# A change to a kernel

A Trainium2 kernel in Tile. Each change is traced through the code before it is run; then its result is given, and at the end why.

## The inputs

From the reference program:

~~~python
D_MODEL = 1024
BATCH = 1
SEQ = 1024
DEPTH = 2
DEC_BATCH = 8
DEC_SEQ = 8
PAST_LEN = 8192
PAGE_SIZE = 128
N_EVEN = (DEPTH + 1) // 2
N_ODD = DEPTH // 2
CONV_W = 4
NORM_EPS = 1e-6
RWKV_HEADS = 8
RWKV_HD = 64
RWKV_W = RWKV_HEADS * RWKV_HD
DECAY_LORA = 64
AAA_LORA = 64
GATE_LORA = 128
RWKV_PROJ = 3 * RWKV_W + DECAY_LORA + AAA_LORA + GATE_LORA
RWKV_GN_EPS = 64e-5
GDN_HEADS = 4
GDN_HD = 128
GDN_W = GDN_HEADS * GDN_HD
GDN_QKV = 3 * GDN_W
GDN_PROJ = GDN_QKV + GDN_W + 2 * GDN_HEADS
GDN_CHUNK = 64
EVEN_PROJ = RWKV_PROJ + GDN_PROJ
MIX_W = RWKV_W + GDN_W
LRU_W = D_MODEL
LRU_HEADS = 8
LRU_BW = LRU_W // LRU_HEADS
LRU_C = 8.0
D_FF = 4 * D_MODEL
kernel_name = 'rwkv7_gdn_rglru_hybrid_step'
_first_inputs = setup_inputs
_narrow_inputs = setup_inputs
~~~

The reference program's inputs, by name, type and shape:

~~~text
x_prompt: float32 [1, 1024, 1024]
x_sample: float32 [8, 8, 1024]
state_rwkv: float32 [1, 8, 8, 64, 64]
state_rwkv_shift: float32 [1, 8, 1792]
state_gdn: float32 [1, 8, 4, 128, 128]
state_gdn_conv: float32 [1, 8, 3, 1536]
state_lru: float32 [1, 8, 1024]
state_lru_conv: float32 [1, 8, 3, 1024]
norm_mix: float32 [2, 1024]
norm_mlp: float32 [2, 1024]
norm_final: float32 [1024]
w_in_even: float32 [1, 1024, 3848]
w_out_even: float32 [1, 1024, 1024]
rwkv_mu: float32 [1, 1792]
rwkv_w0: float32 [1, 512]
rwkv_w2: float32 [1, 64, 512]
rwkv_a0: float32 [1, 512]
rwkv_a2: float32 [1, 64, 512]
rwkv_g2: float32 [1, 128, 512]
rwkv_k_k: float32 [1, 512]
rwkv_k_a: float32 [1, 512]
rwkv_r_k: float32 [1, 8, 64]
rwkv_ln_w: float32 [1, 512]
rwkv_ln_b: float32 [1, 512]
gdn_conv_w: float32 [1, 4, 1536]
gdn_A_log: float32 [1, 4]
gdn_dt_bias: float32 [1, 4]
gdn_norm_w: float32 [1, 128]
w_in_odd: float32 [1, 1024, 2048]
w_out_odd: float32 [1, 1024, 1024]
lru_conv_w: float32 [1, 4, 1024]
lru_conv_b: float32 [1, 1024]
lru_wa: float32 [1, 8, 128, 128]
lru_ba: float32 [1, 8, 128]
lru_wi: float32 [1, 8, 128, 128]
lru_bi: float32 [1, 8, 128]
lru_L: float32 [1, 8, 128]
mlp_up: float32 [2, 1024, 4096]
mlp_down: float32 [2, 4096, 1024]
~~~

## The kernel

This version passes the check below. Parts that the changes do not touch are left out, as marked.

~~~python
import math
from contextlib import ExitStack
from itertools import chain
import numpy as np
import concourse.bass as bass
import concourse.tile as tile
from concourse import mybir
F32 = mybir.dt.float32
F32R = mybir.dt.float32r
AF = mybir.ActivationFunctionType
ALU = mybir.AluOpType
AX = mybir.AxisListType
PSUM = bass.MemoryType.PSUM
DRAM = bass.MemoryType.DRAM
P = 128
# ... lines 16 to 30 left out
def const_layout():
# ... lines 32 to 35 left out
    parts = {
# ... lines 37 to 53 left out
        "sq": (j // 8 == np.arange(8)[None, :]),
# ... lines 55 to 68 left out
MIX = {"in": (14 * P, 1), "sq": (512, 1), "cs": (512, 1), "ee": (520, 1), "av": (512, 1), "kk": (512, 1),
       "bk": (1536, 1), "ga": (1024, 2), "lb": (256, 2), "tb": (256, 2), "rb": (256, 1), "tbtmp": (256, 1),
       "tinv": (512, 3), "qq": (512, 2), "lam": (32, 3), "sg": (P, 3), "ar": (1024, 3), "bonus": (512, 2),
       "uv": (1024, 3), "gr": (1024, 3), "bkt": (1024, 3), "r3": (512, 2), "xg": (512, 2), "s1": (256, 1),
       "yv": (512, 2), "d2": (512, 1), "gS": (512, 2), "gsm": (64, 4),
# ... lines 74 to 79 left out
class Kern:
    def __init__(self, tc, a, o, es, stop=None, dbg=None):
# ... lines 82 to 88 left out
        self.psc = pool("psc", 2, space=PSUM)
# ... lines 90 to 93 left out
        self.dr = pool("dr", space=DRAM)
# ... lines 95 to 100 left out
    def mt(self, tag, n=None):
        c, bufs = MIX[tag]
        bufs = self.more.get(tag, bufs)
        return self.ep.tile([P, c], F32, name=tag, bufs=bufs)[:, :n or c]
# ... lines 105 to 109 left out
    def c(self, k, rows=P):
        o, n = C1000[k]
        return self.ct[:rows, o:o + n] if o < NCONST else self.cg[:rows, o - NCONST:o - NCONST + n]
# ... lines 113 to 117 left out
    def tt(self, out, a, b, op):
        return self.nc.vector.tensor_tensor(out, a, b, op)
    def stt(self, out, a, s, b, op0, op1, **kw):
        return self.nc.vector.scalar_tensor_tensor(out, a, s, b, op0, op1, **kw)
    def mm(self, out, l, r, start=True, stop=True, **kw):
        return self.nc.tensor.matmul(out, l, r, start=start, stop=stop, **kw)
    def tr(self, out, in_, rows=P, base=0):
        return self.nc.tensor.transpose(out, in_, self.c("ident")[base:base + rows, base:base + rows])
    def bank(self, pool=None):
        return (pool or self.psa).tile([P, 512], F32, name="m")
    def setup(self):
        nc, a = self.nc, self.a
        self.et = self.cst.tile([P, 4], F32, name="et")
        for i, e in enumerate((1e-6, 64e-5, 1e-6, 0.0)):
            nc.vector.memset(self.et[:, i:i + 1], e)
        self.ct = self.cst.tile([P, NCONST], F32, name="ct")
        nv = sum(n for _, n in VEC)
        self.vt = self.cst.tile([P, nv + 96], F32, name="vt")
        self.voff = {}
    def setup_vec(self, vp):
        nc, a = self.nc, self.a
        nv = sum(n for _, n in VEC)
# ... lines 140 to 193 left out
    def wload(self, src, kt, f):
        return self.wsplit(self.wraw(src, kt, f), f)
    def wraw(self, src, kt, f):
        out = []
        step = min(kt, max(1, 512 // f))
        for k in range(0, kt, step):
            m = min(step, kt - k)
# ... lines 201 to 249 left out
    def norm(self, h, wname, l):
        xs = self.xtiles()
        self.rs = [None, None]
        for hf, (c0, n, _) in enumerate(HALVES):
            for _ in self.norm_half(hf, lambda f: h[f][:, c0:c0 + n], [x[hf] for x in xs], 8 * l, wname,
                                    self.mid(n), lambda c, m: self.mid(m), ((0, n),)):
                pass
        return xs
    def norm_half(self, hf, h, xs, i, wname, acc, tmp, parts):
        nc = self.nc
        c0, n, chs = HALVES[hf]
        for f in range(8):
# ... lines 262 to 267 left out
            else:
                for o, m in parts:
                    sq = tmp(o, m)
                    self.act(sq, src[:, o:o + m], AF.Square)
                    self.tt(acc[:, o:o + m], acc[:, o:o + m], sq, ALU.add)
            self.stt(lo, src, w, hi.bitcast(F32), ALU.mult, ALU.subtract)
            yield
# ... lines 275 to 285 left out
        for cc, m in chs:
            ps = self.bank()
            o = cc
            while o < cc + m:
# ... lines 290 to 293 left out
                self.mm(ps[:, o - cc:o - cc + k], r[:q, t:t + 1].to_broadcast([q, P]),
# ... lines 295 to 319 left out
    def norm_x(self, xi, h, xs):
# ... lines 321 to 323 left out
        for i, t in enumerate(ts):
# ... lines 325 to 331 left out
        for i, t in enumerate(ts):
# ... lines 333 to 336 left out
        pools = (self.psa, self.psc)
# ... lines 338 to 354 left out
    def ahead(self, f0, f1):
        nc = self.nc
        up = self.a["mlp_up"][0].rearrange("(k p) f -> p k f", p=P)
        for f in range(f0, f1):
            w = self.pre.pop(("up", f), None) or self.wload(up[:, :, f * P:(f + 1) * P], 8, P)
            out = self.mid(TA) if f >= AHEAD[1] else self.mt("fpo", TA)
            for c, m in CH[:2]:
                ps = self.dense(w, 0, P, self.xm, c, m)
                self.relu2(out[:, c:c + m], ps, c, m)
                yield
# ... lines 365 to 405 left out
    def mlp_down(self, l, h, mb):
        down = self.a["mlp_down"][l].rearrange("(k p) f -> p k f", p=P)
        for blk in range(8):
            mids = []
            for j in range(4):
                mh, ml = self.big(F32R), self.big(F32R)
                for c0, n, _ in HALVES:
# ... lines 413 to 422 left out
    def up_fast(self, es, l, h, mb, w_out, ys, xa):
# ... lines 424 to 428 left out
        sp = self.pool(es, "sq")
# ... lines 430 to 432 left out
        ops = [[{} for _ in range(4)] for _ in range(2)]
# ... lines 434 to 443 left out
        def places(half):
            if half == 0:
                for i in range(12):
                    yield [xq.tile([P, 288], F32R, name=f"xe{p}{i}", bufs=1) for p in "hl"]
                for x, y in self.xhalf(self.xpb, TA):
                    for o in (0, 288):
                        yield x[:, o:o + 288], y[:, o:o + 288]
            else:
                for i in chain(range(16, 28), (14, 15), range(14)):
                    x = pair(i)
                    yield x[:, :256], x[:, 256:]
        places = [places(0), places(1)]
        def factors(half):
            for c0, n in pairs[half]:
                acc = self.r(c0, n)
                for f in range(8):
                    src = h[f][:, c0:c0 + n]
                    sq = acc if f == 0 else tmp(n)
                    self.act(sq, src, AF.Square)
                    if f:
                        self.tt(acc, acc, sq, ALU.add)
# ... lines 465 to 475 left out
                for t in range(nt):
                    m = min(P, n - t * P)
                    self.mm(ps[:, t * P:t * P + m], r[:m, t:t + 1].to_broadcast([m, P]), self.c("ident", m)[:, :m])
                self.act(acc, ps[:, :n])
                yield
        def operands(half, ks):
            (a0, n), (b0, _) = pairs[half]
# ... lines 483 to 485 left out
            def part(x, scale=None):
                hi, lo = [t[:, :n] for t in next(places[half])]
# ... lines 488 to 493 left out
            for name in ("B11", "T2", "B21", "T3", "T1", "T4", "B22"):
                for k in ks:
# ... lines 496 to 520 left out
                    yield
        w_out = w_out.rearrange("(k p) f -> p k f", p=P)
        xs = list(zip(xa, xb))
        first = chain(*[operands(0, (k,)) for k in range(4)])
        second = chain(operands(1, (0,)), operands(1, (1,)), operands(1, (2, 3)))
        steps = lambda g, n: [None for _, _ in zip(range(n), g)]
# ... lines 527 to 535 left out
        for hf, (c0, n, chs) in enumerate(HALVES):
            for i, f in enumerate(order):
# ... lines 538 to 548 left out
        fac = chain(factors(0), factors(1))
        def weights(j):
            r11, r12 = self.wraw(up[:, :, 2 * j * P:(2 * j + 1) * P], 8, P)
            r21, r22 = self.wraw(up[:, :, (2 * j + 1) * P:(2 * j + 2) * P], 8, P)
            s1, s2 = [sp.tile([P, 512], F32, name="sw", bufs=2) for _ in range(2)]
            yield self.wsplit([r11], P)
            self.tt(s1, r21, r22, ALU.add)
            self.tt(s2, s1, r11, ALU.subtract)
            yield self.wsplit([s2], P)
            yield self.wsplit([r12], P)
            self.tt(r21, r11, r21, ALU.subtract)
            yield self.wsplit([r21], P)
            self.tt(s2, r12, s2, ALU.subtract)
            yield self.wsplit([s1], P)
            yield self.wsplit([r22], P)
            yield self.wsplit([s2], P)
# ... lines 565 to 570 left out
        def product(j, w, i, half):
            name, b, start = (("B11", "A", 1), ("T2", "B", 1), ("B21", "A", 0), ("T3", "B", 0), ("T1", "C", 1),
                              ("T4", "B", 0), ("B22", "C", 0))[i]
            (a0, n), (b0, _) = pairs[half]
            if start:
                banks[half][b] = self.bank({"A": self.psd, "B": self.psc, "C": self.psa}[b])
            ps = banks[half][b][:, :n]
            for k in range(4):
                (wh, wl), (xh, xl) = w[k], ops[half][k][name]
                for t, (l_, r_) in enumerate(((wh, xh), (wh, xl), (wl, xh))):
# ... lines 581 to 601 left out
        for i, w in enumerate(chain(weights(0), (None, None))):
# ... lines 603 to 612 left out
        for j in range(1, 16):
            for i, w in enumerate(weights(j)):
# ... lines 615 to 653 left out
    def lru(self, h):
        nc, a = self.nc, self.a
        xs = self.norm(h, "norm_mix", 1)
        ys_d = self.dr.tile([P, 8, T], F32, name="yl")
# ... lines 658 to 672 left out
        hh = {}
        def xb(u):
# ... lines 675 to 690 left out
            for c0, n in CHN:
                for g, (t, b) in enumerate(((tr_, "bah"), (ti, "bih"))):
# ... lines 693 to 764 left out
    def final(self, h, t):
# ... lines 766 to 771 left out
        for g, ps in enumerate(pss):
# ... lines 773 to 779 left out
        for g, ps in enumerate(pss):
# ... lines 781 to 785 left out
    def scratch(self, name, cols, zero):
        t = self.dr.tile([P, cols], F32, name=name)
# ... lines 788 to 790 left out
    def blockinv(self, nb, lb, put, get):
# ... lines 792 to 795 left out
        with self.tc.high_priority(PRI):
            for j in range(15):
                r = 15 - j
                tv = tmp[:nb, :r * (j + 1)].rearrange("p (i k) -> p i k", k=j + 1)
                self.tt(tv, lb[:nb, j, j + 1:16, None].to_broadcast([nb, r, j + 1]),
                        tb[:nb, j:j + 1, 0:j + 1].to_broadcast([nb, r, j + 1]), ALU.mult)
                self.tt(tb[:nb, j + 1:16, 0:j + 1], tb[:nb, j + 1:16, 0:j + 1], tv, ALU.subtract)
            nc.vector.tensor_copy(rb[:nb], tb[:nb].rearrange("p i k -> p k i"))
        put(1, tb)
        put(2, rb)
# ... lines 806 to 809 left out
    def tick(self, n=1):
        self.credit += n * self.rate
        while self.credit >= 1:
            self.credit -= 1
            next(self.fill, None)
    def drain(self):
        for _ in self.fill:
            pass
    def even(self):
        nc, a = self.nc, self.a
        self.win = a["w_in_even"][0].rearrange("(k p) f -> p k f", p=P)
        self.gd = self.dr.tile([P, 12, T], F32, name="gd")
        self.gz = self.dr.tile([P, 4, T], F32, name="gz")
        self.gb = self.dr.tile([8, T], F32, name="gb")
        self.rd = [self.dr.tile([P, 14, n], F32, name=f"rd{h}") for h, (_, n, _) in enumerate(HALVES)]
        self.rn = [self.dr.tile([8, n], F32, name=f"rn{h}") for h, (_, n, _) in enumerate(HALVES)]
        self.yg = self.dr.tile([P, 4, T], F32, name="yg")
        self.yr = self.dr.tile([P, 4, T], F32, name="yr")
        self.hp = self.dr.tile([P, 8, T], F32, name="hp")
        self.ma = self.dr.tile([P, AHEAD[2], TA], F32, name="ma")
# ... lines 830 to 844 left out
        with es, self.tc.tile_pool(name="xin", bufs=1, reuse_waits="tile") as xi, \
                self.tc.tile_pool(name="ph1", bufs=1, reuse_waits="tile") as p1:
# ... lines 847 to 849 left out
            self.load_x(xi)
            self.norm_x(xi, 0, xa)
            self.setup_vec(xi)
            for i, k in enumerate(("gdn_A_log", "gdn_dt_bias")):
                src = a[k]
                nc.sync.dma_start(self.ht[:, i, :], bass.AP(tensor=src.tensor, offset=src.offset, ap=[[0, P], [1, 4]]))
            self.rows_in(self.shl, a["state_rwkv_shift"].rearrange("a s d -> (a s) d"), 14, 8)
            g = self.shifted(0)
            for _ in range(6):
                next(g)
            self.norm_x(xi, 1, xb)
            for _ in g:
                pass
            self.gdn_bg()
            nc.gpsimd.dma_start(self.cg, a["consts"][:, NCONST:])
            self.rows_in(self.cvl, a["state_gdn_conv"].rearrange("a s j d -> (a s j) d"), 12, 24)
            for g in (self.delta_in(0), self.delta_z(0)):
                for _ in g:
                    pass
            z = p1.tile([P, 576], F32, name="z")
            nc.gpsimd.memset(z, 0.0)
            self.rscr = [[self.scratch(f"rs{i}{j}", 520, z if j else None) for j in range(3)] for i in range(3)]
            self.gscr = [[self.scratch(f"gs{i}{j}", 516, z if j else None) for j in range(3)] for i in range(2)]
        with self.tc.tile_pool(name="mix", bufs=1, reuse_waits="tile") as ep:
            self.ep, self.more = ep, {}
            W = self.rwkv_start()
            G = self.gdn_start(self.gdn_rates(sp))
            self.credit = 0
            self.fill, self.rate = self.shifted(1), SHIFT_RATE
            for stage in ORDER:
                if stage == "d":
                    self.drain()
                    self.rows_out(self.sho, 14, 9, [(0, 1, self.o["rwkv_shift_p"][0]),
                                                    (1, 9, self.o["rwkv_shift_s"][0])])
                    self.fill, self.rate = self.delta_in(1), DELTA_RATE
                elif stage == "z":
                    self.drain()
                    self.rows_out(self.cvo, 12, 27, [(0, 3, self.o["gdn_conv_p"][0, 0]),
                                                     (3, 27, self.o["gdn_conv_s"][0].rearrange("s j d -> (s j) d"))])
                    self.fill, self.rate = self.delta_z(1), Z_RATE
                elif stage == "o":
                    self.drain()
                    self.fill, self.rate = self.out_half(0), OUT_RATE
                elif stage == "u":
                    self.drain()
                    self.fill, self.rate = chain(self.up_start(), self.ahead(0, AHEAD[0])), UP_RATE
                elif stage[0] == "r":
                    self.rwkv(int(stage[1]), W)
# ... lines 898 to 906 stand in the diff
                                               [:, :, f * P:(f + 1) * P], 8, P)
        keep.close()
    def up_start(self):
        xs = self.xhalf(self.xpb, TA)
        self.rs = [None, None]
        for f, (_, lo) in enumerate(xs):
            self.nc.sync.dma_start(lo.bitcast(F32), self.hp[:, f, :TA])
        yield from self.norm_half(0, lambda f: xs[f][1].bitcast(F32), xs, 0, "norm_mlp", self.mt("fth", TA),
                                  lambda o, m: self.mt("fpp", m), CH[:2])
        self.xm = [(x, x) for x in xs]
    def shifted(self, h):
        nc = self.nc
        c0, n, chs = HALVES[h]
        ss = self.mt("fth", n)[:8]
        todo = []
        for t in self.order:
            pp = self.mt("fpp")
            px = None if h else self.mt("fps").rearrange("p (s t) -> p s t", s=8)[:, :, :9]
            out = self.mt("fpo", n)
            if h == 0:
                nc.gpsimd.memset(pp[:, 0:1], 0.0)
                nc.gpsimd.tensor_copy(px[:, :, 0], self.shl[:, t, :])
            else:
                nc.gpsimd.tensor_copy(pp[:, 0:1], self.edge[:, t:t + 1])
            w = self.pre.pop(t * P, None) or self.wload(self.win[:, :, t * P:(t + 1) * P], 8, P)
            for c, m in chs:
                self.evac(pp, px, 1, self.dense(w, 0, P, self.xs, c, m), c, m, c0, c0 + 512)
                while todo:
                    todo.pop(0)()
                    if t == 12 and not todo:
                        self.act(ss, ss, AF.Sqrt, bias=self.et[:8, 0:1])
                        nc.vector.reciprocal(ss, ss)
                        nc.sync.dma_start(self.rn[h], ss)
                if c < chs[-1][0]:
                    yield
            segs = [(out[:, :512], pp[:, 1:513], pp[:, :512])]
            if h == 0:
                nc.gpsimd.tensor_copy(self.edge[:, t:t + 1], pp[:, 512:513])
                nc.gpsimd.tensor_copy(self.sho[:, t, 1:9], px[:, :, 8])
                segs.append((out[:, 512:].rearrange("p (s t) -> p s t", t=8), px[:, :, 1:9], px[:, :, 0:8]))
            else:
                nc.gpsimd.tensor_copy(self.sho[:, t, 0:1], pp[:, 512:513])
            for dst, cur, prev in segs:
                self.act(dst, cur, AF.Copy, scale=self.v("omu", t))
                self.stt(dst, prev, self.v("rwkv_mu", t), dst, ALU.mult, ALU.add)
            nc.sync.dma_start(self.rd[h][:, t, :], out)
            if 4 <= t < 8:
                todo += [self.head_squares(t, c - c0, m, ss, out[:, c - c0:c - c0 + m]) for c, m in chs]
            yield
    def head_squares(self, t, o, m, ss, x):
        sq = self.mt("fpp", m)
        self.act(sq, x, AF.Square, scale=self.v("rwkv_k_k", t - 4))
        def add():
            ps = self.bank(self.psd)
            self.mm(ps[:8, :m], self.c("heads")[:, 8 * (t - 4):8 * (t - 3)], sq)
# ... lines 962 to 978 left out
    def delta_in(self, h):
# ... lines 980 to 983 left out
        for slot, t in enumerate((4, 5, 6, 7, 0, 1, 2, 3, 8, 9, 10, 11)):
# ... lines 985 to 993 left out
            for c, m in chs:
                self.evac(pp, px, 3, self.dense(w, 0, P, self.xs, c, m), c, m, c0, c0 + 512)
                if c < chs[-1][0]:
                    yield
# ... lines 998 to 1005 left out
            yield
    def delta_z(self, h):
        nc = self.nc
        c0, n, chs = HALVES[h]
        for hd in range(4):
            w = self.wload(self.win[:, :, (26 + hd) * P:(27 + hd) * P], 8, P)
            out = self.mt("fpo", n)
            for c, m in chs:
                self.act(out[:, c - c0:c - c0 + m], self.dense(w, 0, P, self.xs, c, m), AF.Copy, scale=0.5)
                if c < chs[-1][0]:
                    yield
            self.silu(out)
            nc.sync.dma_start(self.gz[:, hd, c0:c0 + n], out)
            yield
    def out_half(self, h):
# ... lines 1021 to 1024 left out
        else:
            xs = [self.ep.tile([P, 1024], F32R, name="xo", tag=t, bufs=MIX[t][1]) for t in ("ar", "uv", "gr", "bkt") * 2]
# ... lines 1027 to 1033 left out
        for f in range(8):
# ... lines 1035 to 1042 left out
            for c, m in chs:
# ... lines 1044 to 1049 left out
                if c < chs[-1][0]:
                    yield
            nc.sync.dma_start(self.hp[:, f, c0:c0 + n], xe)
            yield
    def gdn_rates(self, sp):
# ... lines 1055 to 1060 left out
        for bs, (c0, n, _) in zip(((0, 1, 2, 3, 8), (4, 5, 6, 7)), HALVES):
# ... lines 1062 to 1075 left out
        self.tt(tmp, bt[:, :, 4:8], ht[:, 1:2, :].to_broadcast([P, 9, 4]), ALU.add)
        self.softplus(flat(gg), flat(tmp), 36)
        self.stt(gg, gg, -1.0, ht[:, 0:1, :].to_broadcast([P, 9, 4]), ALU.mult, ALU.mult)
# ... lines 1079 to 1093 left out
        self.tt(gms, gg[:64, 8, :, None].to_broadcast([64, 4, 8]),
                self.c("sq", 64)[:, None, :].to_broadcast([64, 4, 8]), ALU.mult)
        ps = self.bank()
        self.mm(ps[:, :32], self.c("ones", 64), gms.rearrange("p h s -> p (h s)"))
        egs = sp.tile([P, 4, 8], F32, name="egs", bufs=1)
        self.act(egs, ps[:, :32].rearrange("p (h s) -> p h s", s=8), AF.Exp)
        nc.vector.tensor_scalar(negc, egc, -1.0, None, op0=ALU.mult)
        return dict(beta=beta, gg=gg, gc=gc, egc=egc, edl=edl, egl=egl, egs=egs, negc=negc)
# ... lines 1102 to 1106 left out
    def gdn(self, b, X):
        R = self.gdn_block(X["n"], b, X)
# ... lines 1109 to 1118 left out
    def gdn_block(self, n, b, X):
# ... lines 1120 to 1123 left out
        G = self.mt("ar", 8 * m).rearrange("p (a t) -> p a t", a=8)
        nc.sync.dma_start(G, self.gd[:, 0:8, c0:c0 + m])
        V = self.mt("sq", 4 * m).rearrange("p (a t) -> p a t", a=4)
# ... lines 1127 to 1129 left out
        kv = self.mt("uv")
        kt, vk = h4(kv[:, :512]), h4(kv[:, 512:])
# ... lines 1132 to 1134 left out
        nq = self.mt("bkt")
        nt, o1 = h4(nq[:, :512]), h4(nq[:, 512:])
        qr = self.mt("gr")
        qk, r3 = h4(qr[:, :512]), h4(qr[:, 512:])
        for i in range(2):
            p = self.bank()
            for hd in range(4):
                self.tr(p[:m, hd * P:(hd + 1) * P], G[:, 4 * i + hd, :])
            if i == 0:
                self.act(kt[:m], h4(p[:m]))
# ... lines 1145 to 1153 left out
        for hd in range(4):
            self.tr(pv[:m, hd * P:(hd + 1) * P], V[:, hd, :])
        self.tt(vk[:m], h4(pv[:m]), iq[:m, 0:4, None].to_broadcast([m, 4, P]), ALU.mult)
        dd = h4(self.mt("cs"))
        pg = self.bank()
        for hd in range(4):
            self.mm(pg[:m, hd * m:(hd + 1) * m], X["gg"][:m, b, hd:hd + 1].to_broadcast([m, m]),
                    self.c("uts" if samp else "ut", m)[:, :m])
        for hd in range(4):
# ... lines 1163 to 1165 left out
        for i in range(2):
            gv = self.bank()[:m, :4 * m].rearrange("p (h a i) -> p h a i", h=2, a=2)
            for h in range(2):
                hd = 2 * i + h
                self.mm(gv[:, h], G[:, hd, :], G[:, hd:hd + 5:4, :])
# ... lines 1171 to 1185 left out
        def put(i, src):
            nc.sync.dma_start(scr[i](0, blocks), src[:nb])
# ... lines 1188 to 1191 left out
        t, r = self.blockinv(nb, lb, put, get)
# ... lines 1193 to 1195 left out
        else:
# ... lines 1197 to 1201 left out
            for lev, mk in enumerate(("g1", "g2", "g3")):
                q = h4(self.mt("qq"))
                self.tt(q, prod(nt, t), self.c(mk)[:, None, :].to_broadcast([P, 4, P]), ALU.mult)
# ... lines 1205 to 1209 left out
        return dict(m=m, c0=c0, G=G, kt=kt, vk=vk, rq=rq, w=w, qk=qk, r=r, o1=o1, v1=nt, sm=sm)
    def gdn_mid(self, b, R, X, p1, p2):
        nc = self.nc
        m, w = R["m"], R["w"]
        h4 = lambda x: x.rearrange("p (h d) -> p h d", h=4)
        bc = lambda x: x[:, :, None].to_broadcast([m, 4, P])
        x = h4(self.mt("d2"))
        for hd in range(4):
            self.stt(x[:m, hd], p1[:m, hd * P:(hd + 1) * P], X["negc"][:m, b, hd:hd + 1], R["vk"][:m, hd],
                     ALU.mult, ALU.add)
        o1, v1 = R["o1"], R["v1"]
        for hd in range(4):
            self.act(o1[:m, hd], p2[:m, hd * P:(hd + 1) * P], AF.Copy, scale=X["egc"][:m, b, hd:hd + 1])
        pu = self.bank(self.psc)
        for hd in range(4):
            self.mm(pu[:m, hd * P:(hd + 1) * P], R["r"][:m, hd, :m], x[:m, hd])
        self.tt(x[:m], h4(pu[:m]), bc(w[:m, 1]), ALU.mult)
        for hd in range(4):
            self.act(v1[:m, hd], pu[:m, hd * P:(hd + 1) * P], AF.Copy, scale=w[:m, 0, hd:hd + 1])
        return x
    def gdn_chain(self, b, R, X, S):
        nc = self.nc
        G = R["G"]
        p1, p2 = self.bank(self.psc), self.bank(self.psc)
        for hd in range(4):
            self.mm(p1[:, hd * P:(hd + 1) * P], G[:, hd, :], S[:, hd, :])
        for hd in range(4):
            self.mm(p2[:, hd * P:(hd + 1) * P], G[:, 4 + hd, :], S[:, hd, :])
        sn = self.mt("gS").rearrange("p (h d) -> p h d", h=4)
        for hd in range(4):
            self.act(sn[:, hd], S[:, hd], AF.Copy, scale=X["egl"][:, b, hd:hd + 1])
        v2 = self.gdn_mid(b, R, X, p1, p2)
        p3 = self.bank(self.psc)
        for hd in range(4):
            self.mm(p3[:, hd * P:(hd + 1) * P], R["kt"][:, hd, :], v2[:, hd, :])
        self.tt(sn, sn, p3.rearrange("p (h d) -> p h d", h=4), ALU.add)
        return sn
    def gdn_sample(self, R, X):
        nc, a = self.nc, self.a
        G, m = R["G"], R["m"]
        sts = []
        for hd, tag in enumerate(("ar", "uv", "gr", "bkt")):
            sts.append(self.mt(tag).rearrange("p (s v) -> p s v", s=8))
            nc.gpsimd.dma_start(sts[hd], a["state_gdn"][0, :, hd].rearrange("s k v -> k s v"))
        p1, p2 = self.bank(self.psc), self.bank(self.psc)
        for hd in range(4):
            fv = self.bank(self.psp)[:, :P].rearrange("p (a t) -> p a t", a=2)
            for s in range(8):
                self.mm(fv[:, :, s * 8:(s + 1) * 8], sts[hd][:, s, :], G[:, hd:hd + 5:4, s * 8:(s + 1) * 8])
            fs = self.mt("s1", 128).rearrange("p (a t) -> p a t", a=2)
            nc.vector.tensor_copy(fs, fv)
# ... lines 1261 to 1277 stand in the diff
        h4 = lambda x: x.rearrange("p (h d) -> p h d", h=4)
        p4 = self.bank(self.psp)
        for hd in range(4):
            self.mm(p4[:m, hd * P:(hd + 1) * P], R["qk"][:m, hd, :m], R["v1"][:m, hd])
        ot = R["o1"]
        Z = self.mt("yv", 4 * m).rearrange("p (a t) -> p a t", a=4)
        nc.sync.dma_start(Z, self.gz[:, :, R["c0"]:R["c0"] + m])
        self.tt(ot[:m], ot[:m], h4(p4[:m]), ALU.add)
        so = R["sm"][:, 32:36]
        for hd in range(4):
            self.act(p4[:m, hd * P:(hd + 1) * P], ot[:m, hd], AF.Square, accum_out=so[:m, hd:hd + 1])
        sc = P ** -0.5
        f = R["sm"][:m, 40:48].rearrange("p (a h) -> p a h", a=2)
        rq = R["rq"][:m, 4:8]
        self.tt(f[:, 0], rq, rq, ALU.mult)
        self.tt(f[:, 0], f[:, 0], so[:m], ALU.mult)
        self.act(f[:, 0], f[:, 0], AF.Sqrt, bias=self.et[:m, 0:1], scale=sc * sc / P)
        nc.vector.reciprocal(f[:, 0], f[:, 0])
        self.stt(f[:, 1], f[:, 0], sc, rq, ALU.mult, ALU.mult)
        self.tt(ot[:m], ot[:m], f[:, 1, :, None].to_broadcast([m, 4, P]), ALU.mult)
        ps = self.bank(self.psp)
        for hd in range(4):
            self.tr(ps[:, hd * m:(hd + 1) * m], ot[:m, hd, :], rows=m)
        self.stt(Z, ps[:, :4 * m].rearrange("p (a t) -> p a t", a=4), self.v("gdn_norm_w"), Z, ALU.mult, ALU.mult)
        nc.sync.dma_start(self.yg[:, :, R["c0"]:R["c0"] + m], Z)
    def rwkv_start(self):
        nc, a, sp = self.nc, self.a, self.sp
        X = {"n": 0}
        X["wa2"] = sp.tile([P, 512], F32, name="wa2")
        nc.gpsimd.dma_start(X["wa2"][:64], a["rwkv_w2"][0])
        nc.gpsimd.dma_start(X["wa2"][64:], a["rwkv_a2"][0])
        X["g2"] = sp.tile([P, 512], F32, name="g2")
        nc.gpsimd.dma_start(X["g2"], a["rwkv_g2"][0])
        X["scan"] = sp.tile([P, 768], mybir.dt.bfloat16, name="scan")
        for o, n, k, w in ((0, 512, "scan", 64), (512, 256, "scans", 8)):
            nc.vector.tensor_copy(X["scan"][:, o:o + n].rearrange("p (a b) -> p a b", b=w),
                                  self.c(k)[:, None, :].to_broadcast([P, n // w, w]))
        X["st"] = sp.tile([P, 4, 64], F32, name="st", bufs=3)
        nc.gpsimd.memset(X["st"], 0.0)
        return X
    def rwkv(self, b, X):
        nc = self.nc
        R = self.rwkv_block(X["n"], b, X)
        X["n"] += 1
        if b < 8:
            y, X["st"] = self.rwkv_chain(R, X["st"])
        else:
            sts = self.rwkv_states()
# ... lines 1326 to 1332 stand in the diff
                self.tr(ps[:64, p * P:(p + 1) * P], X["st"][:, p, :])
            so = self.mt("d2")[:64]
            nc.vector.tensor_copy(so, ps[:64])
            nc.gpsimd.dma_start(self.o["rwkv_p"][0, 0].rearrange("h v k -> v h k"),
                                so.rearrange("v (h k) -> v h k", k=64))
    def rwkv_block(self, n_, b, X):
        nc = self.nc
        blk = self.c("blk")
        samp = b == 8
        n = 64 if samp else 128
        c0, cpp = COL[b], n // 64
        U, N = 4 * cpp, 4 * n
        S, L = (32, 8) if samp else (U, 64)
        flat = lambda name: self.mt(name, N)
        au = lambda name, **kw: self.mt(name, 2 * N).rearrange("p (u a t) -> p u a t", **kw)
        hu = lambda name: self.mt(name, 2 * N).rearrange("p (h u t) -> p h u t", h=2, t=64)
        v4 = lambda x: x.rearrange("p (a t) -> p a t", a=4)
        v64 = lambda x: x.rearrange("p (u t) -> p u t", t=64)
        f2 = lambda x: x.rearrange("p a t -> p (a t)")
        half = int(c0 >= TA)
        d0 = c0 - TA * half
        rd = self.rd[half]
        rb = self.mt("in", 14 * n).rearrange("p (a t) -> p a t", a=14)
        nc.sync.dma_start(rb, rd[:, :, d0:d0 + n])
        rn = flat("sq")
        for h in range(2):
            src = self.rn[half][h:h + 1, d0:d0 + n]
            stride = self.rn[half].shape[1]
            nc.sync.dma_start(v4(rn[h * 64:h * 64 + 64]), bass.AP(tensor=src.tensor, offset=src.offset,
                                                                  ap=[[0, 64], [2 * stride, 4], [1, n]]))
        xr, xk, xv = f2(rb[:, 0:4]), f2(rb[:, 4:8]), f2(rb[:, 8:12])
        R = dict(n=n, N=N, U=U, cpp=cpp, c0=c0, samp=samp)
        self.act(rb[:64, 12], rb[:64, 12], AF.Tanh)
        sg = self.mt("sg", n)
        self.act(sg, rb[:, 13], AF.Tanh, scale=0.5)
        nc.vector.tensor_scalar(sg, sg, 0.5, 0.5, op0=ALU.mult, op1=ALU.add)
        ps, psr = self.bank(), self.bank()
        for p in range(4):
            for k, m in ((0, 0), (1, 1), (0, 1), (1, 0)):
                f, h64 = p * P + m * 64, slice(k * 64, k * 64 + 64)
                self.mm((ps, psr)[k][m * 64:(m + 1) * 64, p * n:(p + 1) * n], X["wa2"][h64, f:f + 64], rb[h64, 12])
        cs = flat("cs")
        for p in range(4):
            self.act(cs[:, p * n:(p + 1) * n], ps[:, p * n:(p + 1) * n], AF.Tanh, bias=self.v("w0h", p), scale=0.5)
        nc.vector.tensor_scalar(cs, cs, 0.5, 0.5, op0=ALU.mult, op1=ALU.add)
        nc.vector.tensor_tensor_scan(cs, X["scan"][:, 512:] if samp else X["scan"][:, :512], cs, 0.0, ALU.mult, ALU.add)
        e = self.mt("ee", S * (L + 1)).rearrange("p (c t) -> p c t", t=L + 1)
        nc.gpsimd.memset(e[:, :, 0:1], 1.0)
        sv = lambda x: x.rearrange("p (c t) -> p c t", t=L)
        self.act(e[:, :, 1:], sv(cs), AF.Exp, scale=-EMH)
        self.act(cs, cs, AF.Exp, scale=EMH)
        lam = self.mt("lam", S)
        nc.gpsimd.tensor_copy(lam, e[:, :, L])
# ... lines 1386 to 1392 left out
        kf = flat("sq")
# ... lines 1394 to 1399 left out
        ar = au("ar", a=2, t=64)
        bk = self.mt("bk", 3 * N).rearrange("p (u a t) -> p u a t", a=3, t=64)
        self.stt(bk[:, :, 0, :], v64(av), 0.5, v64(cs), ALU.mult, ALU.mult)
        self.tt(bk[:, :, 1, :], v64(kf), v64(cs), ALU.mult)
# ... lines 1404 to 1409 left out
        self.tt(sub(ar[:, :, 0, :]), s4(sv(kk)), s4(e[:, :, 0:L]), ALU.mult)
        self.tt(sub(ar[:, :, 1, :]), s4(sv(xr)), s4(e[:, :, 1:]), ALU.mult)
        self.tick()
        sq = flat("sq")
        for p in range(4):
            q = slice(p * n, (p + 1) * n)
            self.stt(sq[:, q], xr[:, q], self.v("rwkv_r_k", p), kf[:, q], ALU.mult, ALU.mult)
        ps = self.bank()[:, :N]
        self.mm(ps, blk, sq)
        bonus = flat("bonus")
        self.tt(bonus, ps, xv, ALU.mult)
        uv = au("uv", a=2, t=64)
        uvp = uv.rearrange("p (a c) h t -> p a c h t", a=4)
# ... lines 1423 to 1429 left out
        for hh, q, qo in HR:
            self.act(uv[qo, :, hh, :], v64(ps[qo, :N]))
        self.tick()
        ga = hu("ga")
        gr = hu("gr")
        mask = self.c("mgs" if samp else "mg").rearrange("p (a t) -> p a t", a=2)
        for u0 in range(0, U, 4):
            gp = [self.bank(), self.bank()]
            for u in range(u0, u0 + 4):
                for hh, k in ((0, 0), (1, 1), (0, 1), (1, 0)):
                    r = slice(hh * 64, hh * 64 + 64)
                    self.mm(gp[hh][k * 64:(k + 1) * 64, (u - u0) * P:(u - u0 + 1) * P], bk[r, u, hh + k, :],
                            ar[r, u].rearrange("p a t -> p (a t)"))
            for j, g in enumerate((ga, gr)):
                for hh in range(2):
                    gv = gp[hh].rearrange("p (u a t) -> p u a t", a=2, t=64)
                    self.tt(g[:, hh, u0:u0 + 4], gv[:, :, j, :], mask[:, j:j + 1, :].to_broadcast([P, 4, 64]),
                            ALU.mult)
        xg = flat("xg")
        ps = self.bank()
        for u in range(U):
            for hh, q, qo in HR:
                self.mm(ps[q, u * 64:(u + 1) * 64], ga[qo, hh, u, :], uv[qo, u, hh, :])
        self.act(xg, ps[:, :N])
        bkt = hu("bkt")
        for hh, q, qo in HR:
            ps = self.bank()
            for u in range(U):
                nc.tensor.transpose(ps[:, u * 64:(u + 1) * 64],
                                    bk[q, u, hh:hh + 2, :].rearrange("p a t -> p (a t)"), self.c("ident")[q, q])
            self.act(bkt[:, hh], v64(ps[:, :N]))
        self.tick()
        scr = self.rscr[n_ % 2]
        nb = 8 * U
        rows = [[64, 64], [4160, U], [1, 64]]
        blocks = [[1040, nb], [64, 16], [1, 16]]
        for hh in range(2):
            nc.sync.dma_start(scr[0](hh * U * 4160, rows), ga[hh * 64:hh * 64 + 64, hh])
        lb = self.mt("lb").rearrange("p (j i) -> p j i", j=16)
        nc.sync.dma_start(lb[:nb], scr[0](0, blocks))
        def put(k, src):
            nc.sync.dma_start(scr[k](0, blocks), src[:nb])
        def get(k):
            t = v64(flat("tinv"))
            for hh in range(2):
                nc.sync.dma_start(t[hh * 64:hh * 64 + 64], scr[k](hh * U * 4160, rows))
            return t
        t, r = self.blockinv(nb, lb, put, get)
        if samp:
            r3 = v64(flat("r3"))
            nc.gpsimd.tensor_copy(r3, r)
            r = r3
        else:
            def prod(lf, rf):
                ps = self.bank(self.psb)
                for u in range(8):
                    for hh, q, qo in HR:
                        self.mm(ps[q, u * 64:(u + 1) * 64], lf(q, hh, u), rf[q, u, :])
                return v64(ps)
            for lev, mk in enumerate(("q1", "q2")):
                q_ = v64(flat("qq"))
                self.tt(q_, prod(lambda q, hh, u: ga[q, hh, u, :], t),
                        self.c(mk)[:, None, :].to_broadcast([P, 8, 64]), ALU.mult)
                if lev < 1:
                    self.tt(t, t, prod(lambda q, hh, u: r[q, u, :], q_), ALU.subtract)
                r2 = r if lev < 1 else v64(flat("r3"))
# ... lines 1496 to 1502 stand in the diff
        v4 = lambda x: x.rearrange("p (a t) -> p a t", a=4)
        xs = R["xg"][:, :, c]
        self.tt(xs, xs, state, ALU.add)
        up = self.bank(self.psc)
        for p in range(4):
            for hh in range(2):
                q = slice(hh * 64, hh * 64 + 64)
                self.mm(up[q, p * 64:(p + 1) * 64], R["r"][q, p * cpp + c, :], xs[q, p, :])
        self.act(uv[0:64, :, c, 0, :], v4(up[0:64, :256]), AF.Copy, scale=-1.0)
        self.nc.vector.tensor_scalar(uv[64:, :, c, 1, :], v4(up[64:, :256]), -1.0, None, op0=ALU.mult)
    def rwkv_chain(self, R, st):
        ar, uv, gr, bkt = R["ar"], R["uv"], R["gr"], R["bkt"]
        PH = [(p, hh, slice(hh * 64, hh * 64 + 64)) for p in range(4) for hh in range(2)]
        yp = self.bank(self.psp)
        for c in range(2):
            xp = self.bank(self.psc)
            for p, hh, q in PH:
                self.mm(xp[q, p * 64:(p + 1) * 64], ar[q, 2 * p + c, 0, :], st[q, p, :])
            self.rwkv_solve(R, c, xp[:, :256].rearrange("p (a t) -> p a t", a=4))
            sp = self.bank(self.psc)
            for p, hh, q in PH:
                self.mm(sp[q, p * 64:(p + 1) * 64], bkt[:, hh, 2 * p + c, :], uv[:, p, c, hh, :])
            s1 = self.mt("s1").rearrange("p (a t) -> p a t", a=4)
            self.tt(s1, sp[:, :256].rearrange("p (a t) -> p a t", a=4), st, ALU.add)
            sn = self.sp.tile([P, 4, 64], F32, name="st", bufs=3)
            lc = R["lam"].rearrange("p (a c) -> p a c", c=2)[:, :, c:c + 1]
            self.tt(sn, s1, lc.to_broadcast([P, 4, 64]), ALU.mult)
            cols = lambda p: slice((2 * p + c) * 64, (2 * p + c + 1) * 64)
            for p, hh, q in PH:
                self.mm(yp[q, cols(p)], st[q, p, :], ar[q, 2 * p + c, 1, :], start=(c == 0 and p == 0), stop=False,
                        skip_group_check=True)
            for p, hh, q in PH:
                self.mm(yp[q, cols(p)], uv[:, p, c, hh, :], gr[:, hh, 2 * p + c, :], start=False,
                        skip_group_check=True)
            st = sn
            self.tick()
        y = self.mt("yv")
        self.act(y, yp)
        return y, st
    def rwkv_states(self):
        nc, a = self.nc, self.a
        sts = []
        for p in range(4):
            if p % 2 == 0:
                s2 = self.mt(("uv", "bkt")[p // 2]).rearrange("p (a s v) -> p a s v", a=2, s=8)
            st = s2[:, p % 2]
            ps = self.bank(self.psp)
            for s0 in (0, 4):
                sin = self.mt("yv")[:64].rearrange("p (s f) -> p s f", f=P)
                for hh in range(2):
                    nc.sync.dma_start(sin[:, :, hh * 64:(hh + 1) * 64],
                                        a["state_rwkv"][0, s0:s0 + 4, 2 * p + hh].rearrange("s v k -> v s k"))
                for s in range(4):
                    self.tr(ps[:, (s0 + s) * 64:(s0 + s + 1) * 64], sin[:, s, :], rows=64)
            nc.vector.tensor_copy(st, ps.rearrange("p (s v) -> p s v", v=64))
            sts.append(st)
        return sts
    def rwkv_sample(self, R, sts):
        ar, uv, gr = R["ar"], R["uv"], R["gr"]
        HR = [(hh, slice(hh * 64, hh * 64 + 64)) for hh in range(2)]
        fs = self.mt("d2").rearrange("p (c a t) -> p c a t", c=4, a=2)
        fv = self.bank(self.psc).rearrange("p (c a t) -> p c a t", c=4, a=2)
        for p in range(4):
            for hh, q in HR:
                for s in range(8):
                    self.mm(fv[q, p, :, s * 8:(s + 1) * 8], sts[p][q, s, :], ar[q, p, :, s * 8:(s + 1) * 8])
        self.act(fs, fv)
        xp = self.bank(self.psc)
        for p in range(4):
            for hh, q in HR:
                self.mm(xp[q, p * 64:(p + 1) * 64], fs[q, p, 0, :], self.c("ident")[q, q])
        self.rwkv_solve(R, 0, xp[:, :256].rearrange("p (a t) -> p a t", a=4))
        yp = self.bank(self.psp)
        for p in range(4):
            for hh, q in HR:
                self.mm(yp[q, p * 64:(p + 1) * 64], uv[:, p, 0, hh, :], gr[:, hh, p, :])
        y = self.mt("yv", 256)
# ... lines 1580 to 1600 stand in the diff
                for s in range(4):
                    self.tr(ps[:64, s * P:(s + 1) * P], st[:, s0 + s, :])
                nc.vector.tensor_copy(sout, ps[:64].rearrange("p (s f) -> p s f", f=P))
# ... lines 1604 to 1609 stand in the diff
        blk = self.c("blk")
        ps = self.bank(self.psp)[:, :N]
        self.mm(ps, blk, y)
        self.stt(y, ps, -1.0 / 64, y, ALU.mult, ALU.add)
        d2 = self.mt("d2", N)
        self.act(d2, y, AF.Square)
        ps = self.bank(self.psp)
        for p in range(4):
            self.mm(ps[:8, :n], self.c("heads")[:, 8 * p:8 * p + 8], d2[:, p * n:(p + 1) * n], start=(p == 0),
                    stop=(p == 3))
        rs = d2[:8, :n]
        self.act(rs, ps[:8, :n], AF.Sqrt, bias=self.et[:8, 1:2], scale=1.0 / 64)
        nc.vector.reciprocal(rs, rs)
        ps = self.bank(self.psp)
        for p in range(4):
            self.mm(ps[:, p * n:(p + 1) * n], self.c("headst", 8)[:, p * P:(p + 1) * P], rs)
        self.tt(y, y, ps[:, :N], ALU.mult)
        for p in range(4):
            q = slice(p * n, (p + 1) * n)
            self.act(y[:, q], y[:, q], AF.Identity, bias=self.v("rwkv_ln_b", p), scale=self.v("rwkv_ln_w", p))
        self.tt(y, y, R["bonus"], ALU.add)
        ps = self.bank(self.psp)
        for p in range(4):
            self.mm(ps[:, p * n:(p + 1) * n], X["g2"][:, p * P:(p + 1) * P], R["sg"])
        self.tt(y, y, ps[:, :N], ALU.mult)
        nc.gpsimd.dma_start(self.yr[:, :, c0:c0 + n], y.rearrange("p (a t) -> p a t", a=4))
        self.tick()
def body(tc, a, o, stop=None, dbg=None):
    with ExitStack() as es:
        K = Kern(tc, a, o, es, stop, dbg)
        K.setup()
        K.even()
        K.wpools(es, 4 - WBUF[0], 4 - WBUF[1])
        hp = K.pool(es, "h0")
        h = [hp.tile([P, T], F32, name=f"h{f}") for f in range(8)]
        main = ExitStack()
        K.xp = K.pool(main, "xp")
        K.wk = K.pool(main, "wk")
        K.dp = (K.psd, K.psc)
        for _ in K.ahead(*AHEAD[1:]):
            pass
        xb = K.xhalf(K.xp, T - TA)
        for c0, n, _ in HALVES[::-1]:
            for f in range(8):
                tc.nc.sync.dma_start(h[f][:, c0:c0 + n], K.hp[:, f, c0:c0 + n])
        for _ in K.norm_half(1, lambda f: h[f][:, TA:], xb, 0, "norm_mlp", K.mid(512), lambda c, m: K.mid(m),
                             ((0, 512),)):
            pass
# ... lines 1658 to 1660 left out
        mb = K.dr.tile([P, 32, T], F32, name="mb")
# ... lines 1662 to 1665 left out
_INS = ["x_prompt", "x_sample", "state_rwkv", "state_rwkv_shift", "state_gdn", "state_gdn_conv", "state_lru",
# ... lines 1667 to 1670 left out
_OUTS = [("y_prompt", (1, 1024, 1024)), ("y_sample", (8, 8, 1024)), ("rwkv_p", (1, 1, 8, 64, 64)),
         ("rwkv_s", (1, 8, 8, 64, 64)), ("rwkv_shift_p", (1, 1, 1792)), ("rwkv_shift_s", (1, 8, 1792)),
         ("gdn_p", (1, 1, 4, 128, 128)), ("gdn_s", (1, 8, 4, 128, 128)), ("gdn_conv_p", (1, 1, 3, 1536)),
         ("gdn_conv_s", (1, 8, 3, 1536)), ("lru_p", (1, 1, 1024)), ("lru_s", (1, 8, 1024)),
         ("lru_conv_p", (1, 1, 3, 1024)), ("lru_conv_s", (1, 8, 3, 1024))]
def kernel(**inputs):
# ... lines 1677 to 1687 left out
    return tuple(r.results[0]["out_" + k] for k, _ in _OUTS)
~~~

## The check

Each version is built for the chip and then run in the instruction-level simulator with its race detector on. The run must end, and the outputs must be finite and agree with the reference within bounds. A version can fail by a data race, a semaphore race, a deadlock, NaN or inf, wrong values, a read of memory that it has not written, or a refusal by the build. The simulator fills memory that was never written with NaN and refuses most reads of bytes that still belong to an earlier tile. Tile gives a tile its slot at its first write; tiles of one tag take their slots in the order in which the code first writes them, while other ready work may be reordered; a deadlock over slots is found when the kernel is built.

## Change 1, to the kernel above

~~~diff
--- before.py
+++ after.py
@@ -898,9 +898,12 @@
                 else:
                     self.gdn(int(stage[1]), G)
             self.drain()
+            late = chain(self.rwkv_update(), self.gdn_update(G))
             for g in (self.out_half(1), self.ahead(AHEAD[0], AHEAD[1])):
                 for _ in g:
-                    pass
+                    next(late, None)
+            for _ in late:
+                pass
             f = AHEAD[1]
             if f < AHEAD[2]:
                 self.pre["up", f] = self.wload(a["mlp_up"][0].rearrange("(k p) f -> p k f", p=P)
@@ -1261,17 +1264,9 @@
             self.tr(p1[:m, hd * P:(hd + 1) * P], fs[:, 0, :])
             self.tr(p2[:m, hd * P:(hd + 1) * P], fs[:, 1, :])
         v2 = self.gdn_mid(8, R, X, p1, p2)
-        for hd in range(4):
-            for s0 in (0, 4):
-                st = sts[hd][:, s0:s0 + 4]
-                v2m = self.mt("yv")[:64].rearrange("p (s v) -> p s v", s=4)
-                self.tt(v2m, v2[:64, hd:hd + 1, :].to_broadcast([64, 4, P]),
-                        self.c("sq", 64)[:, s0:s0 + 4, None].to_broadcast([64, 4, P]), ALU.mult)
-                self.tt(st, st, X["egs"][:, hd, s0:s0 + 4, None].to_broadcast([P, 4, P]), ALU.mult)
-                p3 = self.bank(self.psc)
-                self.mm(p3, R["kt"][:64, hd, :], v2m.rearrange("p s v -> p (s v)"))
-                self.tt(st, st, p3.rearrange("p (s v) -> p s v", v=P), ALU.add)
-                nc.gpsimd.dma_start(self.o["gdn_s"][0, s0:s0 + 4, hd].rearrange("s k v -> k s v"), st)
+        self.late_g = self.dr.tile([64, 2, 4, P], F32, name="lateg")
+        for i, x in enumerate((v2, R["kt"])):
+            nc.gpsimd.dma_start(self.late_g[:, i], x[:64])
     def gdn_post(self, b, R, X):
         nc = self.nc
         m = R["m"]
@@ -1326,7 +1321,14 @@
             y = self.rwkv_sample(R, sts)
         self.rwkv_post(R, y, X)
         if b == 8:
-            self.rwkv_update(R, sts)
+            self.late_r = self.dr.tile([P, 5 * 1024], F32, name="later")
+            put = lambda i, n, x: self.nc.gpsimd.dma_start(self.late_r[:, i * 512:i * 512 + n], x)
+            put(0, 512, R["uvt"])
+            put(1, 512, R["bkt"].rearrange("p h u t -> p (h u t)"))
+            put(2, 32, R["lam"])
+            for p in (0, 2):
+                put(4 + 2 * p, 512, sts[p].rearrange("p s v -> p (s v)"))
+                put(5 + 2 * p, 512, sts[p + 1].rearrange("p s v -> p (s v)"))
         if b == 7:
             ps = self.bank(self.psp)
             for p in range(4):
@@ -1496,7 +1498,7 @@
                 self.tt(r2, r, prod(lambda q, hh, u: q_[q, u, :], r), ALU.subtract)
                 r = r2
         self.tick()
-        R.update(xg=xg.rearrange("p (a c t) -> p a c t", a=4, t=64), lam=lam, ar=ar, bonus=bonus, uv=uvp, ga=ga, gr=gr, bkt=bkt, r=r, sg=sg)
+        R.update(uvt=uv.rearrange("p u a t -> p (u a t)"), xg=xg.rearrange("p (a c t) -> p a c t", a=4, t=64), lam=lam, ar=ar, bonus=bonus, uv=uvp, ga=ga, gr=gr, bkt=bkt, r=r, sg=sg)
         return R
     def rwkv_solve(self, R, c, state):
         uv, cpp = R["uv"], R["cpp"]
@@ -1580,21 +1582,30 @@
         self.tt(y.rearrange("p (a t) -> p a t", a=4), yp[:, :256].rearrange("p (a t) -> p a t", a=4), fs[:, :, 1, :],
                 ALU.add)
         return y
-    def rwkv_update(self, R, sts):
-        nc = self.nc
-        uv, bkt = R["uv"], R["bkt"]
+    def rwkv_update(self):
+        nc = self.nc
+        ub = self.mt("in", 1024).rearrange("p (i h u t) -> p i h u t", i=2, h=2, t=64)
+        lam = self.mt("sg", 32)
+        nc.gpsimd.dma_start(ub.rearrange("p i h u t -> p (i h u t)"), self.late_r[:, :1024])
+        nc.gpsimd.dma_start(lam, self.late_r[:, 1024:1056])
+        uv = ub[:, 0].rearrange("p h u t -> p (h u t)").rearrange("p (u h t) -> p u h t", h=2, t=64)
+        bkt = ub[:, 1]
         HR = [(hh, slice(hh * 64, hh * 64 + 64)) for hh in range(2)]
         for p in range(4):
-            st = sts[p]
+            st = self.mt("ga", 512)
+            nc.gpsimd.dma_start(st, self.late_r[:, 2048 + p * 512:2560 + p * 512])
+            st = st.rearrange("p (s v) -> p s v", s=8)
+            yield
             sp = self.bank(self.psc)
             for hh, q in HR:
                 uvm = self.mt("d2").rearrange("p (s v) -> p s v", v=64)
-                self.tt(uvm, uv[:, p, 0, hh:hh + 1, :].to_broadcast([P, 8, 64]),
+                self.tt(uvm, uv[:, p, hh:hh + 1, :].to_broadcast([P, 8, 64]),
                         self.c("sq")[:, :, None].to_broadcast([P, 8, 64]), ALU.mult)
                 self.mm(sp[q, :], bkt[:, hh, p, :], uvm.rearrange("p s v -> p (s v)"))
             self.tt(st, st, sp.rearrange("p (s v) -> p s v", v=64), ALU.add)
-            lm = R["lam"][:, p * 8:(p + 1) * 8, None]
+            lm = lam[:, p * 8:(p + 1) * 8, None]
             self.tt(st, st, lm.to_broadcast([P, 8, 64]), ALU.mult)
+            yield
             for s0 in (0, 4):
                 sout = self.mt("yv")[:64].rearrange("p (s f) -> p s f", f=P)
                 ps = self.bank(self.psp)
@@ -1604,6 +1615,26 @@
                 for hh in range(2):
                     nc.gpsimd.dma_start(self.o["rwkv_s"][0, s0:s0 + 4, 2 * p + hh].rearrange("s v k -> v s k"),
                                         sout[:, :, hh * 64:(hh + 1) * 64])
+    def gdn_update(self, X):
+        nc = self.nc
+        v2 = self.mt("cs")[:64].rearrange("p (h v) -> p h v", v=P)
+        kt = self.mt("sq")[:64].rearrange("p (h k) -> p h k", k=P)
+        for i, x in enumerate((v2, kt)):
+            nc.gpsimd.dma_start(x, self.late_g[:, i])
+        for hd in range(4):
+            sts = self.mt("ga").rearrange("p (s v) -> p s v", s=8)
+            nc.gpsimd.dma_start(sts, self.a["state_gdn"][0, :, hd].rearrange("s k v -> k s v"))
+            yield
+            for s0 in (0, 4):
+                st = sts[:, s0:s0 + 4]
+                v2m = self.mt("yv")[:64].rearrange("p (s v) -> p s v", s=4)
+                self.tt(v2m, v2[:, hd:hd + 1, :].to_broadcast([64, 4, P]),
+                        self.c("sq", 64)[:, s0:s0 + 4, None].to_broadcast([64, 4, P]), ALU.mult)
+                self.tt(st, st, X["egs"][:, hd, s0:s0 + 4, None].to_broadcast([P, 4, P]), ALU.mult)
+                p3 = self.bank(self.psc)
+                self.mm(p3, kt[:, hd, :], v2m.rearrange("p s v -> p (s v)"))
+                self.tt(st, st, p3.rearrange("p (s v) -> p s v", v=P), ALU.add)
+                nc.gpsimd.dma_start(self.o["gdn_s"][0, s0:s0 + 4, hd].rearrange("s k v -> k s v"), st)
     def rwkv_post(self, R, y, X):
         nc = self.nc
         n, N, c0 = R["n"], R["N"], R["c0"]
~~~

### Trace

1. Hunks in the diff's order.
   - `even`: builds `late = chain(self.rwkv_update(), self.gdn_update(G))`, advances it once per yield of `out_half(1)` and `ahead(AHEAD[0], AHEAD[1])`, then exhausts it.
   - `gdn_sample`: drops the state update. It adds DRAM tile `late_g` [64, 2, 4, 128] and two gpsimd DMAs from `v2` and `R["kt"]`.
   - `rwkv`, b == 8: adds DRAM tile `late_r` [128, 5120] and seven `put` DMAs.
   - `R.update`: adds `uvt`, a flat view of `uv`.
   - `rwkv_update`: becomes a generator reading `late_r` into tags "in", "sg" and "ga"; it still uses "d2", "yv", `psc` and `psp`.
   - `gdn_update`: new generator with tags "cs", "sq", "ga" and "yv", pool `psc`, and `state_gdn` read again from DRAM.

2. Driving loop. Both generators are lazy, so nothing of them is issued when `late` is built. The first `next(late, None)` follows the first yield of `out_half(1)`. The default `None` absorbs exhaustion, and `for _ in late: pass` finishes the remainder. `rwkv_update` yields after the load and after the state arithmetic for each p, 8 times; `gdn_update` yields once per head, 4 times. Nothing is dropped, whatever the count of yields from `out_half(1)`. The names `late_r` and `late_g` are set during the `ORDER` loop, when `rwkv(8, ...)` and `gdn(8, ...)` run, before this point provided that both stages are in `ORDER`, whose lines are left out.

3. `late_g`. `v2` is the `x` of `gdn_mid`, tag "d2" viewed as [P, 4, 128]; `x[:64]` is [64, 4, 128]. `R["kt"][:64]` has the same shape, and so has `late_g[:, i]`. The reads `self.late_g[:, 0]` and `self.late_g[:, 1]` go into "cs" and "sq" tiles cut to 64 rows and split into 4 by 128. Writer and reader cover the same 2 by 512 columns. Does the batch-8 block write 64 rows of `v2`? `m` is `R["m"]`; the former `v2[:64, hd:hd + 1, :]` operand and the 64-row `kt` operand describe that extent, and `self.tt(x[:m], ...)` fills it. This closes.

4. `X["egs"]`. The removed code read `X["egs"]` with the X that `self.gdn(int(stage[1]), G)` passes; the new code receives `G`, the same object. `egs` comes from `sp.tile(... bufs=1)`, outside the mix pool's tags. The update of `st` needs the original state, which is reloaded from `state_gdn` with the same rearrangement as `sts[hd]` had. The arithmetic per head and per `s0` equals the removed block. Closed by the matching lines.

5. Contents of `uvt`, `bkt` and `lam`. For b == 8, n = 64, so N = 256, U = 4 and S = 32. `uv` is `mt("uv", 512)` viewed as (u=4, a=2, t=64); flattened it is 512 columns. `bkt` is (h=2, u=4, t=64), 512 columns. `put(0, 512, ...)` writes 0 to 511, `put(1, 512, ...)` 512 to 1023, and `put(2, 32, ...)` 1024 to 1055. The loads take `[:, :1024]` and `[:, 1024:1056]`.
   `ub[:, 0]` is flattened and re-split as (u h t) with h=2 and t=64, giving u=4, so `uv[:, p, hh:hh + 1, :]` is the former `uv[:, p, 0, hh:hh + 1, :]` with c=1. `bkt[:, hh, p, :]` is unchanged. Is `uvt` taken too early? It is a view, and the DMA is issued after `rwkv_sample`, whose `rwkv_solve` writes the `uv` tile; Tile orders the DMA behind those writes. These columns close.

6. The four states in `late_r`. Each `sts[p]` is [P, 8, 64], 512 columns. The writer is
   `for p in (0, 2):` with `put(4 + 2 * p, 512, sts[p]...)` and `put(5 + 2 * p, 512, sts[p + 1]...)`, where `put` targets `i * 512`.
   - p = 0: i = 4, columns 2048 to 2559, `sts[0]`; i = 5, columns 2560 to 3071, `sts[1]`.
   - p = 2: i = 8, columns 4096 to 4607, `sts[2]`; i = 9, columns 4608 to 5119, `sts[3]`.
   The last column, 5119, fits the width of 5120.
   The reader is `self.late_r[:, 2048 + p * 512:2560 + p * 512]`.
   - p = 0: 2048 to 2559, which holds `sts[0]`.
   - p = 1: 2560 to 3071, which holds `sts[1]`.
   - p = 2: 3072 to 3583. Which `put` wrote it? That needs i = 6, and the values of i are 0, 1, 2, 4, 5, 8 and 9. None does.
   - p = 3: 3584 to 4095, needing i = 7. None does.
   So the reader strides one 512 block per p while the writer jumps two blocks per unit of p. `late_r` is written nowhere else in the printed code, and `dr.tile` under its own name gives no initial value. Columns 3072 to 4095 are unwritten, and the saved `sts[2]` and `sts[3]` are never read.

7. What follows from the unwritten columns. The load is an in-bounds DMA on a live tile. The simulator fills unwritten memory with NaN, so the "ga" tile for p = 2 receives NaN. `self.tt(st, st, sp..., ALU.add)` and the multiplication by `lm` keep NaN. The transposes then put it in `ps`, `sout` copies it, and the DMAs write `o["rwkv_s"][0, s0:s0 + 4, 2 * p + hh]`: heads 4 to 7 of every sample. Schedule does not matter, because no instruction ever fills those columns.

8. Slots, since a build deadlock would come earlier. "ga" has two buffers; successive `st` tiles are finished before the third is first written in code order. "in", "cs", "sq" and "d2" have one buffer each (unless `self.more` changes them), and the new tiles follow users whose last accesses are earlier in code. `out_half(1)` holds "ar", "uv", "gr" and "bkt" twice each against three buffers, and neither generator takes those tags. The remaining tags of `out_half` are in lines left out; no cycle is visible.

9. Engine legality. The new DMAs run between SBUF and DRAM only; the Trainium skill's PSUM page bars DMA from PSUM, and no `put` operand is a bank. The PSUM consumers are VectorE as before, with one PSUM input each. The SBUF operands have the widths traced in steps 3 and 5. Nothing fails here.

10. Weighing. The certain fault is step 6: half of the recurrent states are reloaded from columns that nobody wrote. It is met on every schedule, after a build in which no printed line forces a refusal. The root is a read of unwritten DRAM, which could be reported under that name; with the NaN fill the more likely form is NaN passing through the VectorE add into `rwkv_s`. The forecast is failure by NaN, with an unwritten-read report second.

Verdict before the run: it produces NaN or inf (chance of passing: 3 in 100).

### Result

The version produced NaN or inf.

~~~text
NonfiniteError: later_6352 has 65536 nan elements, 100%
~~~

## Trying a fix

Step 6 found this. `later_6352` is `late_r`; 65536 NaN elements are 128 partitions by 512 columns, exactly one `st` load in `rwkv_update`, likely p = 2. The block index in `put` must advance once per p; mending the writer also fills the reader's existing contiguous range.

~~~diff
--- before.py
+++ after.py
@@ -1328,6 +1328,6 @@
             put(2, 32, R["lam"])
             for p in (0, 2):
-                put(4 + 2 * p, 512, sts[p].rearrange("p s v -> p (s v)"))
-                put(5 + 2 * p, 512, sts[p + 1].rearrange("p s v -> p (s v)"))
+                put(4 + p, 512, sts[p].rearrange("p s v -> p (s v)"))
+                put(5 + p, 512, sts[p + 1].rearrange("p s v -> p (s v)"))
         if b == 7:
             ps = self.bank(self.psp)
~~~

The blocks become 4, 5, 6 and 7, so the states fill columns 2048 to 4095, the range that the four loads read in the same order. The tile of 5120 columns still holds them, and no tile or DMA is added. The build already passed with these slots. What remains is a fault that the NaN stop hid, in `gdn_update` or in ordering; the traced views and arithmetic match the removed code, so a pass is likely. Chance of passing: 92 in 100.

The patched version passed the check.

The run confirms that the states now land in the columns that `rwkv_update` loads; the patched version was not run on a chip. The patch cures the fault and gives up nothing of the change. Columns 4096 to 5119 of `late_r` are now unused, so its width could be 4096. The pass also leaves no failure in `gdn_update` under this check. The forecast held, and the check shows no other place that needs mending.

## Why change 1 failed

A slice of a scratch tile that is reloaded must have been written at the same columns. That rule comes from the code, and the check's NaN fill exposes a breach of it. Before the change `rwkv_update` used `sts[p]` directly, so no state could be misplaced.

The result would be wrong on a chip too (not run): `sts[2]` and `sts[3]` lie in unread columns, so heads 4 to 7 of `rwkv_s` would be computed from whatever that DRAM held.

The trace in hindsight. The forecast was right, and step 6 decided it by listing i against the columns read. One prediction is false. Step 10: "NaN passing through the VectorE add into `rwkv_s`". The report came at the DRAM tile, before any VectorE add on the unwritten slice. Step 7 predicts the same path from the "ga" tile on, and this run did not reach that either. Step 2 rested on `ORDER`, left out; step 8 on unprinted tags of `out_half`. The run reached a simulated read of `late_r`, which comes after the build, so `late_r` and `late_g` had both been set when `late` was advanced, and the build had found no slot deadlock; the patched version, which takes the same tags, agrees. No second fault showed.

To carry over. When data is saved to a scratch tile by block index and reloaded by column offset, list the columns of every write and every read for each trip of the loop, and compare the two lists.
